# A change to a kernel

A Trainium2 kernel in raw Bass. Each change is traced through the code before it is run; then its result is given, and at the end why.

## The inputs

From the reference program:

~~~python
D_MODEL = 1024
BATCH = 1
SEQ = 512
DEPTH = 1
POOL_WINDOWS = (2, 4, 8, 16)
POOL_GROUPS = 4
POOL_GROUP_DIM = 128
POOL_WIDTH = POOL_GROUPS * POOL_GROUP_DIM
ATTN_HEADS = 8
ATTN_HEAD_DIM = 128
ATTN_WIDTH = ATTN_HEADS * ATTN_HEAD_DIM
KV_DIM = ATTN_HEAD_DIM
IDX_HEADS = 4
IDX_DIM = 64
TOPK_MAX = 256
Q_BLOCK = 128
N_BUCKETS = 32
MAX_DISTANCE = 128
N_MEM = 256
MEM_HEADS = 4
MEM_HEAD_DIM = 128
MEM_WIDTH = MEM_HEADS * MEM_HEAD_DIM
D_FF = -(-8 * D_MODEL // (3 * 256)) * 256
EPS = 1e-6
IN_SPLITS = (POOL_WIDTH, ATTN_WIDTH, KV_DIM, KV_DIM, IDX_HEADS * IDX_DIM, IDX_DIM, IDX_HEADS, D_MODEL, D_MODEL)
IN_WIDTH = sum(IN_SPLITS)
DEPTH_2 = 2
HEAD_DIM = 64
ATTN_WIDTH_2 = D_MODEL
N_Q_HEADS = ATTN_WIDTH_2 // HEAD_DIM
N_KV_HEADS = N_Q_HEADS // 4
Q_PER_KV = N_Q_HEADS // N_KV_HEADS
KV_WIDTH = N_KV_HEADS * HEAD_DIM
WINDOW = 128
ATTN_BLOCK = 128
D_INNER = D_MODEL
SSM_HEAD_DIM = 64
N_SSM_HEADS = D_INNER // SSM_HEAD_DIM
N_SSM_GROUPS = 2
D_STATE = 128
def setup_inputs(seed=0):
    out = dict(first_inputs(seed))
    for name, value in second_inputs(seed + 1).items():
        if name != "x":
            out[name + "_2"] = value
    return out
def setup_inputs(seed=0):
    import zlib
    import numpy as np
    out = dict(_drawn_inputs(seed))
    spreads = {}
    factors = {'norm_mix_post': 3.158,
     'pool_scale': 2.955,
     'norm_mem_pre': 3.69,
     'norm_mem_post': 3.562,
     'norm_ffn_pre': 3.335,
     'norm_ffn_post': 4.828,
     'conv_b_2': 7.653,
     'd_skip_2': 3.964,
     'ssm_norm_w_2': 24.552,
     'sinks_2': 4.912}
    for name, (base, spread) in spreads.items():
        noise = np.random.default_rng([zlib.crc32(name.encode()), seed]).standard_normal(out[name].shape)
        drawn = base * np.exp(spread * noise) if base else spread * noise
        out[name] = __import__('jax').numpy.asarray(drawn.astype(out[name].dtype))
    for name, factor in factors.items():
        out[name] = (out[name] * factor).astype(out[name].dtype)
    return out
~~~

## The kernel

This version passes the check below. Parts that the changes do not touch are left out, as marked.

~~~python
from contextlib import ExitStack
import numpy as np
import concourse.bass as bass
from concourse import mybir
F32 = mybir.dt.float32
F32R = mybir.dt.float32r
I32 = mybir.dt.int32
ALU = mybir.AluOpType
ACT = mybir.ActivationFunctionType
AX = mybir.AxisListType.X
P = 128
T = 512
# ... lines 13 to 52 left out
SIGNALS = (
# ... lines 54 to 57 left out
    "hi", "squared", "rstd", "copied", "relu", "rowed", "exped", "tanhed", "conv_begun",
    "lo", "summed", "scaled", "step", "indexed", "chosen", "masked", "evened", "moved", "gated", "updated",
    "convolved", "decay", "chunked", "merged",
)
class Memory:
    def __init__(self, nc, ctx, ins, out):
# ... lines 64 to 69 left out
        self.bank, self.unit = {}, {}
# ... lines 71 to 88 left out
        self.psum = [ctx.enter_context(nc.psum_tensor(f"bank{b}", [P, T], F32)) for b in range(8)]
# ... lines 90 to 112 left out
        self.vM = at("vM", Z + 4, [P, 2, T])
        self.qM = at("qM", Z + 8, [P, 4, T])
        self.PM = at("PM", Z + 57, [P, 2, 4 * NM])
        self.PMT = at("PMT", Z + 65, [P, 2, 2 * T])
        self.MAH = at("MAH", Z + 73, [P, 4, T], F32R)
        self.MAL = at("MAL", Z + 81, [P, 4, T], F32R)
# ... lines 119 to 229 left out
def tensor_program(e, m, s):
    psum = m.psum
    emptied = {}
    place = {"block": 0, "tile": 0}
    A_hi, A_lo = (lambda k: m.AH[:, k, :]), (lambda k: m.AL[:, k, :])
    def free(b):
        if b in emptied:
            e.wait_ge(*emptied[b])
    def product(o, hi, lo, nk, key, ks=None, cols=P, more=False, need=None, parts="hl"):
        for k in ks or range(nk):
# ... lines 240 to 245 left out
            if "h" in parts:
                w = e.matmul(o, wh, hi(k), start=k == 0, stop=False, skip_group_check=True)
                if b == 0 and u:
                    w.then_inc(*s["unit_read"].add(u - 1))
                w = e.matmul(o, wl, hi(k), start=False, stop=False, skip_group_check=True)
            if "l" in parts:
                w = e.matmul(o, wh, lo(k), start=False, stop=k == nk - 1, skip_group_check=True)
# ... lines 253 to 257 left out
    def next_bank():
        place["tile"] += 1
        return place["tile"] % 2
    def dense(hi, lo, nk, key, reader, n=T, at=None, **how):
        b = m.bank[key] = next_bank() if at is None else at
        free(b)
        product(psum[b][0:how.get("cols", P), 0:n], hi, lo, nk, key, **how)
        emptied[b] = s[reader](*key)
    def group(hi, lo, nk, keys, reader, stage, between=None, before=None):
        m.bank.update((key, 2 + i) for i, key in enumerate(keys))
        for k in range(nk):
            if before:
                before(k)
            e.wait_ge(*s["hi"](*stage, k))
            at = place["block"]
            for i, key in enumerate(keys):
                if k == 0:
                    free(2 + i)
                product(psum[2 + i][:, :], hi, lo, nk, key, ks=[k], more=True, parts="h")
# ... lines 277 to 279 left out
            e.wait_ge(*s["lo"](*stage, k))
            for i, key in enumerate(keys):
                product(psum[2 + i][:, :], hi, lo, nk, key, ks=[k], more=True, parts="l")
        for i, key in enumerate(keys):
            emptied[2 + i] = s[reader](*key)
    def mm(o, l, r, start, stop):
        return e.matmul(o, l, r, start=start, stop=stop, skip_group_check=True)
# ... lines 287 to 289 left out
    def keep_at_work(n):
        free(5)
        for i in range(n):
            mm(psum[5][:, 0:256], m.IDENT, m.CON[:, 0:256], True, True)
    def total(key, n=KD, nt=NT):
        e.wait_ge(*s["summed"](key, n - 2))
        free(7)
        for q in range(nt):
            mm(psum[7][:, q:q + 1], m.SUMS[:, q * P:(q + 1) * P], m.ONEC, q == 0, False)
        e.wait_ge(*s["squared"](key, n - 1))
        for q in range(nt):
            w = mm(psum[7][:, q:q + 1], m.SQ[:, (n - 1) % 2, q * P:(q + 1) * P], m.ONEC, False, True)
        w.then_inc(*s["total"].add(key))
        emptied[7] = s["step"](key, "v")
    def spread(key, slot, c=None, nt=NT):
        c = 36 + 8 * slot if c is None else c
        e.wait_ge(*s["step"](key, "root"))
        free(6)
        for q in range(nt):
            w = mm(psum[6][:, q * P:(q + 1) * P], m.ST[:, c + q:c + q + 1].to_broadcast([P, P]), m.IDENT, q == 0, True)
        w.then_inc(*s["spread"].add(key))
        emptied[6] = s["updated"]("x", key, KD - 1) if key in ("out", "memout", "down") else s["rstd"](key)
    def shifted_total(L, k):
        e.wait_ge(*s["updated"]("z", L, k))
        first = k == KD - 2
        if first:
            free(6)
        for q in range(NT):
            w = mm(psum[6][:, q:q + 1], m.X[:, k, q * P:(q + 1) * P], m.ONEC, first and q == 0, not first)
        if first:
            e.wait_ge(*s["summed"](("ln", L), k))
            free(7)
            src = m.SUMS
        else:
            w.then_inc(*s["total"].add("rest", L))
            emptied[6] = s["step"](("ln", L), "rest")
            e.wait_ge(*s["squared"](("ln", L), k))
            src = m.SQ[:, k % 2, :]
        for q in range(NT):
            w = mm(psum[7][:, q:q + 1], src[:, q * P:(q + 1) * P], m.ONEC, first and q == 0, not first)
        if not first:
            w.then_inc(*s["total"].add(("ln", L)))
            emptied[7] = s["step"](("ln", L), "v")
    def shifted_spread(L, b, c, made, reader):
        e.wait_ge(*s["step"](("ln", L), made))
        free(b)
        for q in range(NT):
            w = mm(psum[b][:, q * P:(q + 1) * P], m.ST[:, c + q:c + q + 1].to_broadcast([P, P]), m.IDENT, q == 0, True)
        w.then_inc(*s["spread"].add(("ln", L), b))
        emptied[b] = reader
    e.wait_ge(*s["zeros"]())
    for i in range(WARM):
        mm(psum[7][:, :], m.UP[:, 0, 0:P], m.UP[:, 0, 0:T], True, True)
# ... lines 343 to 352 left out
    emptied[2] = s["indexed"]("w")
    dense(A_hi, A_lo, KD, ("pool", 0), "scaled")
    e.wait_ge(*s["scaled"]("v"))
    free(5)
# ... lines 357 to 359 left out
    emptied[5] = s["copied"]("v")
    def index_scores(q, heads=range(4)):
# ... lines 362 to 364 left out
        for h in heads:
            half, b = slice(64 * (h % 2), 64 * (h % 2) + 64), 2 + h % 2
            free(b)
            mm(psum[b][:, 0:keys], m.qI[half, h // 2, q * P:(q + 1) * P], m.kI[half, 0:keys], True, True).then_inc(
                *s["scores"].add("index", q, h))
            emptied[b] = s["relu"](q, h)
    index_scores(1)
    for g in range(4):
        if g < 3:
            dense(A_hi, A_lo, KD, ("pool", g + 1), "scaled")
        if g == 0:
            free(4)
            mm(psum[4][0:8, 0:384], m.PAR[0:32, Q_TAB:Q_TAB + 8], m.CON[0:32, C_HOT:C_HOT + 384], True, True).then_inc(
                *s["rows"].add())
            emptied[4] = s["rowed"]()
    def poolgate(j):
        dense(A_hi, A_lo, KD, ("poolgate", j), "gated")
    def pool_part(j):
        dense(lambda k: m.BH[:, 4 + k, :], lambda k: m.BL[:, 4 + k, :], 4, ("a", j), "merged", more=j % 2 == 0,
              need=lambda k: e.wait_ge(*s["lo"]("mixed", k)))
    poolgate(0)
    index_scores(2, (0, 1))
    for g in range(4):
        e.wait_ge(*s["lo"]("pooled", g))
        dense(lambda k: m.BH[:, g, :], lambda k: m.BL[:, g, :], 1, ("mixed", g), "lo", more=g < 3)
# ... lines 390 to 397 left out
        poolgate(j + 1)
        pool_part(j)
        pool_part(j + 1)
    def query(h):
        dense(A_hi, A_lo, KD, ("q", h), "scaled")
    def logits(h):
        t = h % 2
        e.wait_ge(*s["scaled"]("q", h))
        for q, (b, c, last) in ((0, (2, 0, 0)), (2, (2, 128, 1)), (1, (3, 0, 1)), (3, (4, 0, 1))):
            keys = (q + 1) * P
            if c == 0:
                free(b)
            w = mm(psum[b][:, c:c + keys], m.qC[:, t, q * P:(q + 1) * P], m.kT[:, 0:keys], c == 0, True)
            if last:
                w.then_inc(*s["scores"].add("att", h, b))
        for b in (2, 3, 4):
            emptied[b] = s["masked"](h, b)
    def turn_probs(h):
        t = h % 2
        e.wait_ge(*s["evened"](h))
        for b, blocks in ((5, (0,)), (6, (1, 3)), (7, (2,))):
            free(b)
            c = 0
            for kb in blocks:
                for q in range(kb, NT):
                    w = turn(psum[b][:, c:c + P], m.PR[:, t, MASK_AT[q] + kb * P:MASK_AT[q] + (kb + 1) * P])
                    c += P
            w.then_inc(*s["turned"].add("att", h, b))
            emptied[b] = s["moved"](h) if b == 6 else s["copied"]("pt", h, b)
    def weigh_values(h):
        t, b = h % 2, next_bank()
        m.bank["att", h] = b
        e.wait_ge(*s["copied"]("pt", h, 7))
        e.wait_ge(*s["moved"](h))
        free(b)
        for kb in range(NT):
            w = mm(psum[b][:, kb * P:T], m.vTM[:, kb, :], m.PT[:, t, TURN_AT[kb]:TURN_AT[kb] + T - kb * P],
                   kb == 0, kb == NT - 1)
        w.then_inc(*s["values"].add("att", h))
        emptied[b] = s["lo"]("att", h)
    e.wait_ge(*s["copied"]("v"))
    def attgate(j):
        dense(A_hi, A_lo, KD, ("attgate", j), "gated", at=2 + j % 2 if j > 1 else None)
    query(0)
    attgate(0)
    logits(0)
    query(1)
    attgate(1)
    logits(1)
    query(2)
    turn_probs(0)
    weigh_values(0)
    logits(2)
    turn_probs(1)
    for h in range(3, 8):
        query(h)
        weigh_values(h - 2)
        logits(h)
        turn_probs(h - 1)
    attgate(2)
    weigh_values(6)
    turn_probs(7)
    attgate(3)
    weigh_values(7)
    for j in range(KD):
        dense(lambda k: m.BH[:, k, :], lambda k: m.BL[:, k, :], KD, ("b", j), "updated",
              need=lambda k: e.wait_ge(*s["lo"]("att", k)))
        if 0 < j < KD - 3:
            attgate(j + 3)
    group(A_hi, A_lo, KD, [("out", j) for j in range(4)], "copied", ("merged",))
    total("memrows", nt=2)
    for j in range(4, KD):
        dense(A_hi, A_lo, KD, ("out", j), "copied")
    total("out")
    spread("memrows", 0, c=48, nt=2)
    for j in range(4):
        dense(lambda k: m.MH[:, k, :], lambda k: m.ML[:, k, :], KD, ("km", j), "scaled", n=NM,
              need=lambda k: e.wait_ge(*s["lo"]("memrows", k)))
        if j == 1:
            spread("out", 1)
# ... lines 478 to 484 stand in the diff
        e.wait_ge(*split(m, s, u))
        for kk in range(2):
            k = 2 * v + kk
            for t in range(2):
                o, tk, w = psum[vb[t]][:, :], slice(t * P, (t + 1) * P), slice(kk * T, (kk + 1) * T)
                if k == 0:
                    free(vb[t])
                first = mm(o, m.MH[:, k, tk], m.WH[:, u % RING, w], k == 0, False)
                if kk == 0 and t == 0:
                    first.then_inc(*s["unit_read"].add(u - 1))
                mm(o, m.MH[:, k, tk], m.WL[:, u % RING, w], False, False)
                last = mm(o, m.ML[:, k, tk], m.WH[:, u % RING, w], False, k == KD - 1)
                if k == KD - 1:
                    last.then_inc(*s["tile"].add("vm", t))
                    emptied[vb[t]] = s["scaled"]("vm", t)
        place["block"] += BLOCKS
    def mem_logits(h):
        e.wait_ge(*s["scaled"]("qm", h))
        e.wait_ge(*s["scaled"]("km", 3))
        for q in range(NT):
            b = 2 + 2 * (h % 2) + q // 2
            if q % 2 == 0:
                free(b)
            w = mm(psum[b][:, (q % 2) * NM:(q % 2 + 1) * NM], m.qM[:, h, q * P:(q + 1) * P], m.kM[:, h, :],
                   q % 2 == 0, True)
            if q % 2:
                w.then_inc(*s["scores"].add("mem", h, q))
                emptied[b] = s["exped"]("mem", h, q)
    def mem_turn(h):
        t = h % 2
        e.wait_ge(*s["evened"]("mem", h))
        for b in range(2):
            free(b)
            for q in range(NT):
                w = turn(psum[b][:, q * P:(q + 1) * P], m.PM[:, t, q * NM + b * P:q * NM + (b + 1) * P])
            w.then_inc(*s["turned"].add("mem", h, b))
            emptied[b] = s["moved"]("mem", h) if b else s["copied"]("pmt", h)
    def mem_values(h):
# ... lines 523 to 533 stand in the diff
    mem_logits(0)
    value_unit(2)
    mem_logits(1)
    value_unit(3)
    mem_turn(0)
    mem_logits(2)
    mem_values(0)
    mem_turn(1)
    mem_logits(3)
    mem_values(1)
    mem_turn(2)
    def mem_head(k):
        if k == 2:
            mem_turn(3)
        elif k:
            mem_values(2 if k == 1 else 3)
    MA = (lambda k: m.MAH[:, k, :]), (lambda k: m.MAL[:, k, :])
    group(*MA, 4, [("memout", j) for j in range(4)], "copied", ("mematt",), before=mem_head)
    for j in range(4, KD):
        dense(*MA, 4, ("memout", j), "copied", more=j % 2 == 0)
    total("memout")
    keep_at_work(4)
    spread("memout", 1)
    keep_at_work(5)
    group(A_hi, A_lo, KD, [("gate", 0), ("up", 0), ("gate", 1), ("up", 1)], "scaled", ("ffn",),
          between=lambda: total("ffn"))
    spread("ffn", 0)
    for j in range(2, KF):
        dense(A_hi, A_lo, KD, ("gate", j), "scaled")
        dense(A_hi, A_lo, KD, ("up", j), "scaled")
    for j in range(KD):
        dense(lambda k: m.DH[:, k, :], lambda k: m.DL[:, k, :], KF, ("down", j), "copied",
              need=lambda k: e.wait_ge(*s["lo"]("d", k)))
    total("down")
    keep_at_work(4)
    spread("down", 1)
    keep_at_work(5)
    for L in range(2):
        def step_rates():
            b = m.bank["dt", L] = next_bank()
            free(b)
            u = place["block"] // BLOCKS
            e.wait_ge(*s[f"raw{u % RING}"](u))
            for k in range(KD):
                row = 64 * (k % 2)
                w = mm(psum[b][row:row + 64, :], m.RAW[:, u % RING, k * P:k * P + 64], m.X[:, k, :], k < 2, k >= KD - 2)
                if k == 0:
                    w.then_inc(*s["unit_read"].add(u - 1))
            w.then_inc(*s["tile"].add("dt", L))
            m.unit["dt", L] = u
            place["block"] += BLOCKS
            emptied[b] = s["scaled"]("dt", L)
        group(A_hi, A_lo, KD, [("xbc", L, j) for j in range(4)], "convolved", ("layer", L))
        step_rates()
        for i in range(2):
            dense(A_hi, A_lo, KD, ("kw", L, i), "copied")
        for i in range(2):
            dense(A_hi, A_lo, KD, ("vw", L, i), "copied")
        for j in range(4, 12):
            dense(A_hi, A_lo, KD, ("xbc", L, j), "convolved")
            if j == 4:
                for i in range(2):
                    e.wait_ge(*s["copied"]("vw", L, i))
                    free(3 + i)
                    for q in range(NT):
                        w = turn(psum[3 + i][:, q * P:(q + 1) * P], m.vWF[:, i, q * P:(q + 1) * P])
                    w.then_inc(*s["turned"].add("vw", L, i))
                    emptied[3 + i] = s["moved"]("vw", L, i)
            if j == 6:
                e.wait_ge(*s["decay"](L))
                free(2)
                for c in range(NT):
                    c16 = slice(16 * c, 16 * c + 16)
                    w = turn(psum[2][:, c16], m.dtF[0:16, c * P:(c + 1) * P])
                    w = turn(psum[2][:, 64 + 16 * c:80 + 16 * c], m.acF[0:16, c * P:(c + 1) * P])
                    w = mm(psum[2][:, 128 + 16 * c:144 + 16 * c],
                           m.acF[0:16, (c + 1) * P - 1:(c + 1) * P].to_broadcast([16, P]), m.IDENT[0:16, 0:16], True, True)
                w.then_inc(*s["turned"].add("dt", L))
                emptied[2] = s["moved"]("dt", L)
        e.wait_ge(*s["moved"]("vw", L, 1))
        def win_query(c, t):
            dense(A_hi, A_lo, KD, ("qw", L, c, t), "copied")
        def win_logits(c, t):
            e.wait_ge(*s["copied"]("qw", L, c, t))
            for q in (1, 2, 3, 0):
                for hh in range(2):
                    half = slice(64 * hh, 64 * hh + 64)
                    b, c0, n = 2 + 2 * hh + WIN_AT[q] // T, WIN_AT[q] % T, 256 if q else P
                    if c0 == 0:
                        free(b)
                    w = mm(psum[b][:, c0:c0 + n], m.qW[half, t, q * P:(q + 1) * P],
# ... lines 625 to 627 left out
            for hh in range(2):
                for b in (2 + 2 * hh, 3 + 2 * hh):
                    emptied[b] = s["masked"]("win", L, c, t, hh, b)
        def win_turn(c, t):
            for hh in range(2):
                pw = [m.PW[hh][:, WIN_AT[q]:WIN_AT[q] + (256 if q else P)] for q in range(NT)]
                e.wait_ge(*s["exped"]("win", L, c, t, hh))
                for kb in range(NT):
                    b, c0 = 2 + 2 * hh + kb // 2, (kb % 2) * 256
                    if c0 == 0:
                        free(b)
# ... lines 639 to 641 left out
                    if kb % 2:
                        w.then_inc(*s["turned"].add("win", L, c, t, hh, b))
                        emptied[b] = s["copied"]("pwt", L, c, t, hh, b)
        def win_weights(c, t):
            b = m.bank["winweight", L, c, t] = next_bank()
            e.wait_ge(*s["step"]("winweight", L, c, t))
            free(b)
            turn(psum[b][0:8, 0:P], m.ST[:, 48 + 8 * t:56 + 8 * t]).then_inc(*s["turned"].add("winweight", L, c, t))
            emptied[b] = s["moved"]("winweight", L, c, t)
        def win_values(c, t):
            e.wait_ge(*s["copied"]("pwt", L, c, t, 0, 3))
            e.wait_ge(*s["copied"]("pwt", L, c, t, 1, 5))
            free(6)
            for q in range(NT):
                for back in range(2 if q else 1):
                    for hh in range(2):
                        at = (q - 1) * 256 + P if back else q * 256
                        w = mm(psum[6][64 * hh:64 * hh + 64, q * P:(q + 1) * P],
# ... lines 660 to 662 left out
            emptied[6] = s["gated"]("win", L, c, t)
        def gate_half(c, t, part, b):
            if part == 0:
                m.bank["za", L, c, t] = b
                free(b)
            product(psum[b][:, :], A_hi, A_lo, KD, ("za", L, c, t), ks=range(4 * part, 4 * part + 4), more=part == 0)
            emptied[b] = s["gated"]("za", L, c, t)
        def chunk_begin(c):
            ck = slice(c * P, (c + 1) * P)
            b = m.bank["cb", L, c] = next_bank()
            free(b)
            for g in range(2):
                mm(psum[b][:, g * P:(g + 1) * P], m.bF[:, g, ck], m.cF[:, g, ck], g == 0, True)
# ... lines 676 to 678 left out
            emptied[b] = s["copied"]("bt", L, c)
        def chunk_x(c, g):
            b = m.bank["x", L, c, g] = next_bank()
            free(b)
# ... lines 683 to 685 left out
            emptied[b] = s["chunked"]("xdt", L, c, g)
        def chunk_state(c, g):
# ... lines 688 to 691 left out
            free(7)
            mm(psum[7][:, :], m.bT[:, c % 2, g, :], m.XDD[:, :], True, True).then_inc(*s["chunk"].add("state", L, c, g))
            emptied[7] = s["chunked"]("pv", L, c, g)
        def chunk_out(c, g):
            e.wait_ge(*s["chunked"]("mx", L, c, g))
            free(7)
            for h in range(8):
                hd = g * 8 + h
                o = psum[7][64 * (h % 2):64 * (h % 2) + 64, (h // 2) * P:(h // 2 + 1) * P]
                if c:
                    mm(o, m.PV[:, hd * 64:(hd + 1) * 64], m.CEX[:, h, :], h < 2, False)
                w = mm(o, m.XDT[:, hd * 64:(hd + 1) * 64], m.MX[:, h, :], h < 2 and c == 0, True)
            w.then_inc(*s["chunk"].add("y", L, c, g))
            emptied[7] = s["chunked"]("y", L, c, g)
# ... lines 706 to 709 left out
        for c in range(NT):
# ... lines 711 to 722 left out
            zb = next_bank()
# ... lines 724 to 729 left out
            zb = next_bank()
# ... lines 731 to 747 left out
        def two_tiles(ks):
            for k in ks:
                at = place["block"]
                for part in ("hi", "lo"):
                    e.wait_ge(*s[part]("layerout", L, k))
                    place["block"] = at
                    for i in range(2):
                        if k == 0 and part == "hi":
                            free(banks[i])
                        product(psum[banks[i]][:, :], O_hi, O_lo, 2 * KD, ("z", L, i), ks=[k], more=True, parts=part[0])
                        emptied[banks[i]] = s["updated"]("z", L, i)
# ... lines 759 to 765 left out
        def shift():
            e.wait_ge(*s["summed"]("z", L, KD - 3))
            free(6)
            mm(psum[6][:, :], m.CON[:, C_ONE:C_ONE + P], m.SUMS[:, :], True, True).then_inc(*s["total"].add("shift", L))
            emptied[6] = s["rstd"]("shift", L)
        for j, at, between in ((KD - 2, 4, shift), (KD - 1, 2 * KD - 4, lambda: shifted_total(L, KD - 2))):
            key = ("z", L, j)
            b = m.bank[key] = next_bank()
            free(b)
# ... lines 775 to 777 left out
            emptied[b] = s["updated"](*key)
# ... lines 779 to 785 left out
def scalar_program(e, m, s, n_units):
# ... lines 787 to 798 left out
    def copy(o, src, signal, *key, scale=1.0):
        e.activation(o, src, ACT.Copy, scale=scale).then_inc(*s[signal].add(*key))
# ... lines 801 to 806 left out
    def rstd(key, slot, nt=NT):
        e.wait_ge(*s["spread"](key))
        copy(m.RSTD[:, slot, 0:nt * P], m.psum[6][:, 0:nt * P], "rstd", key)
# ... lines 810 to 814 left out
    def x_group(stage, gain, update, first):
        for k in range(KD):
            e.wait_ge(*s["updated"]("x", update, k))
            copy(m.AH[:, k, :], m.X[:, k, :], "hi", stage, k, scale=gain(k))
            square(stage, k, m.X[:, k, :])
            feed_group(first, k)
    def project(stage, Y, j):
        e.wait_ge(*s["tile"](stage, j))
        square(stage, j, bank(stage, j))
        copy(Y[:, j, :], bank(stage, j), "copied", stage, j)
# ... lines 825 to 827 left out
    for k in range(KD):
# ... lines 829 to 831 left out
        copy(m.AH[:, k, :], m.X[:, k, :], "hi", "mix", k, scale=m.PAR[:, Q_MIXPRE + k:Q_MIXPRE + k + 1])
# ... lines 833 to 837 left out
    copy(m.vTM[:, :, :].rearrange("p a b -> p (a b)"), m.psum[5][:, :], "copied", "v")
# ... lines 839 to 849 left out
    for g in range(4):
        e.wait_ge(*s["step"]("pooled", g))
        copy(m.BH[:, g, :], m.UP[:, 1 + g % 2, 16:T + 16], "hi", "pooled", g)
        feed(m.unit["pool", g] + 4)
        if g == 0:
            e.wait_ge(*s["rows"]())
            copy(m.ROW[0:8, :], m.psum[4][0:8, 0:384], "rowed")
# ... lines 857 to 862 left out
    for g in range(4):
        e.wait_ge(*s["tile"]("mixed", g))
        copy(m.BH[:, 4 + g, :], bank("mixed", g), "hi", "mixed", g, scale=m.PAR[:, Q_PSCALE + g:Q_PSCALE + g + 1])
# ... lines 866 to 876 left out
        t = h % 2
        for q in (1, 2, 3, 0):
            pr = m.PR[:, t, MASK_AT[q]:MASK_AT[q] + (q + 1) * P]
            e.wait_ge(*s["step"]("max", h, q))
            e.activation(pr, pr, ACT.Exp, bias=m.ST[:, 4 * t + q:4 * t + q + 1],
                         accum_out=m.ST[:, 8 + 4 * t + q:9 + 4 * t + q]).then_inc(*s["exped"].add("att", h, q))
        feed(m.unit["q", h] + 3)
    def probs_out(h):
        for b, c, n in ((5, TURN_AT[0], 512), (7, TURN_AT[2], 256)):
            e.wait_ge(*s["turned"]("att", h, b))
            copy(m.PT[:, h % 2, c:c + n], m.psum[b][:, 0:n], "copied", "pt", h, b)
    def att_hi(h):
        e.wait_ge(*s["values"]("att", h))
        copy(m.BH[:, h, :], bank("att", h), "hi", "att", h)
    def att_gate(j):
        e.wait_ge(*s["gated"]("attgate", j))
        tanh(m.SQ[:, j % 2, :], m.SQ[:, j % 2, :], "attgate", j)
    att_gate(0)
    feed(m.unit["attgate", 0] + 3)
    for h in range(8):
        if h > 1:
            att_hi(h - 2)
        if h:
            probs_out(h - 1)
        exponents(h)
        if h == 0:
            att_gate(1)
            feed(m.unit["attgate", 1] + 3)
    att_hi(6)
    feed(m.unit["attgate", 2] + 3)
    probs_out(7)
    feed(m.unit["attgate", 2] + 4)
    att_hi(7)
    e.wait_ge(*s["lo"]("att", 7))
    e.dma_start(m.memX[:, :, :], m.ins["mem"]).then_inc(*s["mem"].add())
    feed(m.unit["b", 0] + 3)
    for j in range(2, KD):
        att_gate(j)
        feed(m.unit["b", j - 2] + 4)
    feed(m.unit["b", KD - 1] + 2)
    for k in range(KD):
        e.wait_ge(*s["step"]("merge", k))
        copy(m.AH[:, k, :], m.G[:, k, :], "hi", "merged", k, scale=0.5)
        if k > 5:
            feed(m.unit["b", KD - 1] + k - 3)
    first = m.unit["out", 0] - 3
    e.wait_ge(*s["mem"]())
    for k in range(KD):
        copy(m.MH[:, k, :], m.memX[:, k, :], "hi", "memrows", k, scale=m.PAR[:, Q_MEMKV + k:Q_MEMKV + k + 1])
        if k == 3:
            feed(first + 4)
    feed(first + 5)
    for k in range(KD):
        square("memrows", k, m.memX[:, k, :], nt=2)
    feed(first + 6)
    for j in range(KD):
        if j == 0:
            e.wait_ge(*s["total"]("memrows"))
        project("out", m.G, j)
        if j > 2:
            feed(m.unit["out", j] + (4 if j == 3 else 3))
    rstd("memrows", 0, nt=2)
    feed(m.unit["km", 0] + 3)
    feed(m.unit["km", 3] + 3)
    x_group("mem", lambda k: m.PAR[:, Q_MEMPRE + k:Q_MEMPRE + k + 1], "out", m.unit["qm", 0] - 3)
    rstd("mem", 0)
    vm = m.unit["qm", 0] + 1
    feed(vm + 3)
    def mem_exponents(h):
        t = h % 2
        e.wait_ge(*s["step"]("memmax", h))
        if h > 1:
            e.wait_ge(*s["turned"]("mem", h - 2, 1))
        for q in range(NT):
            b = 2 + 2 * t + q // 2
            e.activation(m.PM[:, t, q * NM:(q + 1) * NM], m.psum[b][:, (q % 2) * NM:(q % 2 + 1) * NM], ACT.Exp,
                         scale=ATT_SCALE, bias=m.ST[:, 4 * t + q:4 * t + q + 1],
                         accum_out=m.ST[:, 8 + 4 * t + q:9 + 4 * t + q]).then_inc(*s["exped"].add("mem", h, q))
    def mem_probs_out(h):
        e.wait_ge(*s["turned"]("mem", h, 0))
# ... lines 957 to 971 stand in the diff
    mem_probs_out(2)
    mem_hi(2)
    feed(vm + 7)
    mem_probs_out(3)
    mem_hi(3)
    feed(vm + 8)
    for j in range(KD):
        project("memout", m.G, j)
        if j in (3, 5):
            feed(m.unit["memout", j] + 4)
    x_group("ffn", lambda k: m.PAR[:, Q_FFNPRE + k:Q_FFNPRE + k + 1], "memout", m.unit["gate", 0] - 3)
    rstd("ffn", 0)
    feed(m.unit["gate", 0] + 4)
    def swish(j):
        e.wait_ge(*s["scaled"]("gate", j))
        tanh(m.SQ[:, j % 2, :], m.HG[:, j % 2, :], "gate", j)
    def d_hi(j):
        e.wait_ge(*s["scaled"]("up", j))
        copy(m.DH[:, j, :], m.HG[:, j % 2, :], "hi", "d", j, scale=0.5)
    swish(0)
    swish(1)
    d_hi(0)
    d_hi(1)
    for j in range(2, KF):
        swish(j)
        feed(m.unit["gate", j] + 3)
        d_hi(j)
        feed(m.unit["up", j] + 3)
    for j in range(KD):
        feed(m.unit["down", j] + 3)
        project("down", m.YF, j)
    for k in range(KD):
        e.wait_ge(*s["updated"]("x", "down", k))
        copy(m.AH[:, k, :], m.X[:, k, :], "hi", "layer", 0, k)
        feed_group(m.unit["down", KD - 1] + 1, k)
    for L in range(2):
        def begin(j):
            e.wait_ge(*s["tile"]("xbc", L, j))
            if j > 1:
                e.wait_ge(*s["step"]("conv", L, j - 2))
            e.activation(m.ACV[:, j % 2, :], bank("xbc", L, j), ACT.Identity,
                         scale=m.LPARS[:, L, L_CW + 4 * j + 3:L_CW + 4 * j + 4],
                         bias=m.LPARS[:, L, L_CB + j:L_CB + j + 1]).then_inc(*s["conv_begun"].add(L, j))
        def conv_gate(j):
            e.wait_ge(*s["convolved"]("xbc", L, j))
            tanh(m.TCV[:, j % 2, :], m.ACV[:, j % 2, :], "conv", L, j, scale=1.0)
        e.wait_ge(*s["step"]("lp", L))
        begin(0)
        feed(m.unit["dt", L] + 3)
        def key_value(name, o, i):
            e.wait_ge(*s["tile"](name, L, i))
            copy(o[:, i, :], bank(name, L, i), "copied", name, L, i)
            feed(m.unit[name, L, i] + 4)
        for j in range(1, 12):
            if j == 4:
                conv_gate(3)
                key_value("kw", m.kW, 1)
                e.wait_ge(*s["step"]("one more", L))
                e.activation(m.dtF[0:16, :], m.DTW[0:16, 2, :], ACT.Ln).then_inc(*s["exped"].add("log", L))
                key_value("vw", m.vWF, 0)
                key_value("vw", m.vWF, 1)
            begin(j)
            if 4 <= j < 11:
                feed(m.unit["xbc", L, j] + 4)
            if j == 3:
                key_value("kw", m.kW, 0)
            if j != 4:
                conv_gate(j - 1)
            if j == 2:
                feed(m.unit["dt", L] + 4)
            if j == 3:
                e.activation(m.ST[0:16, 56:57], m.LPARS[0:16, L, L_ALOG:L_ALOG + 1], ACT.Exp).then_inc(
                    *s["exped"].add("a", L))
                e.wait_ge(*s["step"]("abs", L))
                e.activation(m.DTW[0:16, 1, :], m.DTW[0:16, 1, :], ACT.Exp, scale=-1.0).then_inc(
                    *s["exped"].add("dt", L))
            if j == 9:
                e.wait_ge(*s["step"]("end", L))
                e.activation(m.TM[:, 3, :], m.TM[:, 3, :], ACT.Exp).then_inc(*s["exped"].add("end", L))
                e.activation(m.TM[:, 4, :], m.TM[:, 2, :], ACT.Exp).then_inc(*s["exped"].add("carry", L))
        conv_gate(11)
        feed(m.unit["xbc", L, 11] + 3)
        def win_query(c, t):
            e.wait_ge(*s["tile"]("qw", L, c, t))
            copy(m.qW[:, t, :], bank("qw", L, c, t), "copied", "qw", L, c, t)
            feed(m.unit["qw", L, c, t] + 3)
        def b_turned(c):
            e.wait_ge(*s["chunk"]("cb", L, c))
            e.wait_ge(*s["chunked"]("cbt", L, c))
            copy(m.bT[:, c % 2, :, :].rearrange("p a b -> p (a b)"), bank("cb", L, c)[:, 256:512], "copied", "bt", L, c)
# ... lines 1062 to 1070 left out
        def win_probs_out(c, t):
            for hh in range(2):
                for b, c0, n in ((2 + 2 * hh, 0, 512), (3 + 2 * hh, 512, 384)):
                    e.wait_ge(*s["turned"]("win", L, c, t, hh, b))
                    copy(m.PWT[hh][:, c0:c0 + n], m.psum[b][:, 0:n], "copied", "pwt", L, c, t, hh, b)
# ... lines 1076 to 1108 left out
        def out_hi(k):
# ... lines 1110 to 1112 left out
            copy(out_high(m, k), src, "hi", "layerout", L, k)
# ... lines 1114 to 1142 left out
        copy(m.RSTD[:, 0, :], m.psum[6][:, :], "rstd", "shift", L, scale=1.0 / ((KD - 2) * P))
# ... lines 1144 to 1150 left out
        copy(m.RSTD[:, 1, :], m.psum[6][:, :], "rstd", "rest", L)
        for k in range(KD):
# ... lines 1153 to 1155 left out
            if L == 0:
                e.wait_ge(*s["copied"]("ln", L, k))
                copy(m.AH[:, k, :], m.X[:, k, :], "hi", "layer", 1, k)
                feed_group(m.unit["z", 0, KD - 1] + 1, k)
def vector_program(e, m, s, n_units):
# ... lines 1161 to 1183 left out
    def low(o, src, hi, *key, scale=1.0):
        e.wait_ge(*s["hi"](*key))
        stt(o, src, scale, hi.bitcast(F32), ALU.mult, ALU.subtract).then_inc(*s["lo"].add(*key))
# ... lines 1187 to 1225 left out
    def x_lo(stage, base, k):
        low(m.AL[:, k, :], m.X[:, k, :], m.AH[:, k, :], stage, k, scale=m.PAR[:, base + k:base + k + 1])
# ... lines 1228 to 1301 left out
    for g, win in enumerate(POOL_WINDOWS):
# ... lines 1303 to 1320 left out
        low(m.BL[:, g, :], src[:, N0:N1], m.BH[:, g, :], "pooled", g)
# ... lines 1322 to 1325 left out
    for g in range(4):
        low(m.BL[:, 4 + g, :], bank("mixed", g), m.BH[:, 4 + g, :], "mixed", g,
# ... lines 1328 to 1379 left out
    def att_lo(h):
        low(m.BL[:, h, :], bank("att", h), m.BH[:, h, :], "att", h)
# ... lines 1382 to 1393 left out
    def merged_lo(k):
        low(m.AL[:, k, :], m.G[:, k, :], m.AH[:, k, :], "merged", k, scale=0.5)
# ... lines 1396 to 1410 left out
    feed(m.unit["q", 2] + 1)
    probs_out(0)
    normalise(1)
    feed(m.unit["q", 2] + 2)
    att_lo(0)
    masks(2)
    probs_out(1)
    maxima(2)
    for h in range(3, 8):
        query(h)
        feed(m.unit["q", h] + 2)
        normalise(h - 1)
        att_lo(h - 2)
        masks(h)
        probs_out(h - 1)
        maxima(h)
    normalise(7)
    att_lo(6)
    feed(m.unit["attgate", 2] + 3)
    probs_out(7)
    att_lo(7)
    feed(m.unit["attgate", 2] + 4)
    for j in range(KD):
        if j == 6:
            for k in range(3):
                merged_lo(k)
        merge(j)
        if j < KD - 2:
            att_gate(j + 2)
            feed(m.unit["b", j] + 3)
        elif j == KD - 2:
            feed(m.unit["b", KD - 1] + 2)
            for k in range(3, 6):
                merged_lo(k)
    for k in (6, 7):
        merged_lo(k)
        feed(m.unit["b", KD - 1] + k - 3)
    first = m.unit["out", 0] - 3
    for k in range(KD):
        low(m.ML[:, k, :], m.memX[:, k, :], m.MH[:, k, :], "memrows", k, scale=m.PAR[:, Q_MEMKV + k:Q_MEMKV + k + 1])
    feed(first + 5)
    for k in range(1, KD - 1):
        add_square("memrows", k, nt=2)
    feed(first + 6)
    inverse_root("memrows", 0, EPS1, nt=2, c=48)
    for k in range(1, KD - 1):
        add_square("out", k)
        if k > 2:
            feed(m.unit["out", k] + (4 if k == 3 else 3))
    inverse_root("out", 1, EPS1)
    feed(m.unit["out", KD - 1] + 3)
    e.wait_ge(*s["rstd"]("memrows"))
    for j in range(4):
        scaled(m.kM[:, j, :], bank("km", j)[:, 0:NM], "km", j, by=m.RSTD[:, 0, 0:NM])
        feed(m.unit["km", j] + 3)
    x_group("mem", Q_MEMPRE, "out", m.G, Q_MIXPOST, m.unit["qm", 0] - 3)
    vm = m.unit["qm", 0] + 1
    e.wait_ge(*s["rstd"]("mem"))
    for h in range(4):
        scaled(m.qM[:, h, :], bank("qm", h), "qm", h)
    def mem_logits(h):
        t = h % 2
        mx = ST[:, 4 * t:4 * t + 4]
        for q in (1, 3):
            e.wait_ge(*s["scores"]("mem", h, q))
            e.tensor_reduce(mx[:, q - 1:q + 1], m.psum[2 + 2 * t + q // 2][:, :].rearrange("p (a b) -> p a b", a=2), AX,
                            ALU.max, negate=True).then_inc(*step("memmaxes", h, q))
        after("memmaxes", h, 3)
        e.tensor_scalar(mx, mx, ATT_SCALE, None, ALU.mult, ALU.bypass).then_inc(*step("memmax", h))
    def mem_normalise(h):
        t = h % 2
        den = ST[:, 8 + 4 * t:12 + 4 * t]
        e.wait_ge(*s["exped"]("mem", h, 3))
        e.reciprocal(den, den).then_inc(*step("memweight", h))
        after("memweight", h)
        for q in range(NT):
            pr = m.PM[:, t, q * NM:(q + 1) * NM]
            i = e.tensor_scalar(pr, pr, den[:, q:q + 1], None, ALU.mult, ALU.bypass)
        i.then_inc(*s["evened"].add("mem", h))
    def mem_probs_out(h):
# ... lines 1491 to 1503 stand in the diff
    mem_probs_out(0)
# ... lines 1505 to 1512 stand in the diff
    mem_lo(1)
    mem_probs_out(2)
    mem_normalise(3)
    mem_lo(2)
    feed(vm + 7)
    mem_probs_out(3)
    mem_lo(3)
    feed(vm + 8)
    for k in range(1, KD - 1):
        add_square("memout", k)
        if k in (3, 5):
            feed(m.unit["memout", k] + 4)
    inverse_root("memout", 1, EPS1)
    x_group("ffn", Q_FFNPRE, "memout", m.G, Q_MEMPOST, m.unit["gate", 0] - 3)
    e.wait_ge(*s["rstd"]("ffn"))
    def gate(j):
        scaled(m.HG[:, j % 2, :], bank("gate", j), "gate", j)
    def up(j):
        hg = m.HG[:, j % 2, :]
        e.wait_ge(*s["tanhed"]("gate", j))
        stt(hg, m.SQ[:, j % 2, :], 1.0, hg, ALU.add, ALU.mult).then_inc(*step("swish", j))
        after("swish", j)
        e.tensor_tensor(hg, hg, R0, ALU.mult).then_inc(*step("swish scaled", j))
        if j > 1:
            feed(m.unit["gate", j] + 3)
        after("swish scaled", j)
        scaled(hg, bank("up", j), "up", j, by=hg)
        e.wait_ge(*s["scaled"]("up", j))
        low(m.DL[:, j, :], hg, m.DH[:, j, :], "d", j, scale=0.5)
        feed(m.unit["up", j] + 3 if j > 1 else m.unit["gate", 0] + 4)
    def layer_parameters():
        e.wait_ge(*s["lpar"]())
        for L in range(2):
            taps, sinks = m.LPARS[:, L, L_CW:L_CW + 60], m.LPARS[:, L, L_SINK:L_SINK + 16]
            e.tensor_scalar(taps, taps, 0.5, None, ALU.mult, ALU.bypass)
            e.tensor_copy(m.SINKB[:, L, :], sinks).then_inc(*step("sinks", L))
            after("sinks", L)
            e.tensor_scalar(sinks, sinks, -8.0, None, ALU.mult, ALU.bypass).then_inc(*step("lp", L))
    gate(0)
    gate(1)
    up(0)
    up(1)
    for j in range(2, KF):
        gate(j)
        up(j)
        if j == 3:
            layer_parameters()
    for k in range(KD):
        feed(m.unit["down", k] + 3)
        if 0 < k < KD - 1:
            add_square("down", k)
    inverse_root("down", 1, EPS1)
    e.wait_ge(*s["spread"]("down"))
    for k in range(KD):
        update("down", m.YF, Q_FFNPOST, k)
        low(m.AL[:, k, :], m.X[:, k, :], m.AH[:, k, :], "layer", 0, k)
        feed_group(m.unit["down", KD - 1] + 1, k)
    for L in range(2):
        LP = m.LPARS[:, L, :]
        def taps(j):
            acc, o = m.ACV[:, j % 2, :], bank("xbc", L, j)
            e.wait_ge(*s["conv_begun"](L, j))
            for tap in (2, 1, 0):
                d = 3 - tap
                c = L_CW + 4 * j + tap
                i = stt(acc[:, d:T], o[:, 0:T - d], LP[:, c:c + 1], acc[:, d:T], ALU.mult, ALU.add)
                if tap:
                    i.then_inc(*step("tap", L, j, tap))
                    after("tap", L, j, tap)
                else:
                    i.then_inc(*s["convolved"].add("xbc", L, j))
        def conv_out(j):
            dst = m.XS[:, j, :] if j < 8 else (m.bF[:, j - 8, :] if j < 10 else m.cF[:, j - 10, :])
            e.wait_ge(*s["tanhed"]("conv", L, j))
            stt(dst, m.TCV[:, j % 2, :], 1.0, m.ACV[:, j % 2, :], ALU.add, ALU.mult).then_inc(*step("conv", L, j))
        v, e1, u, t1 = (m.DTW[0:16, i, :] for i in range(4))
        dt, a16 = m.dtF[0:16, :], ST[0:16, 56:57]
        def decay_steps(n):
            if n == 0:
                stt(e1, v, -1.0, v, ALU.mult, ALU.max).then_inc(*step("abs", L))
# ... lines 1593 to 1788 left out
        def out_lo(k):
            low(m.OL[:, k, :], m.ATT[:, k, :] if k < KD else m.XS[:, k - KD, :], out_high(m, k), "layerout", L, k)
# ... lines 1791 to 1884 left out
        for j in range(KD + 1):
# ... lines 1886 to 1889 left out
            if L == 0 and j:
                low(m.AL[:, j - 1, :], m.X[:, j - 1, :], m.AH[:, j - 1, :], "layer", 1, j - 1)
# ... lines 1892 to 2048 left out
~~~

## The check

Each version is built for the chip and then run in the instruction-level simulator with its race detector on. The run must end, and the outputs must be finite and agree with the reference within bounds. A version can fail by a data race, a semaphore race, a deadlock, NaN or inf, wrong values, a read of memory that it has not written, or a refusal by the build. The simulator fills memory that was never written with NaN and refuses most reads of bytes that still belong to an earlier tile.

## Change 1, to the kernel above

~~~diff
--- before.py
+++ after.py
@@ -478,7 +478,7 @@
     keep_at_work(8)
     group(A_hi, A_lo, KD, [("qm", h) for h in range(4)], "scaled", ("mem",),
           between=lambda: total("mem"))
-    vb = [next_bank(), next_bank()]
+    vb = [7, 1]
     m.bank.update({("vm", 0): vb[0], ("vm", 1): vb[1]})
     def value_unit(v):
         u = place["block"] // BLOCKS
@@ -523,11 +523,12 @@
         e.wait_ge(*s["copied"]("pmt", h))
         e.wait_ge(*s["moved"]("mem", h))
         e.wait_ge(*s["scaled"]("vm", 1))
-        free(6)
+        o = 6 + h % 2
+        free(o)
         for b in range(2):
-            w = mm(psum[6][:, :], m.vM[:, b, h * P:(h + 1) * P], m.PMT[:, h % 2, b * T:(b + 1) * T], b == 0, b == 1)
+            w = mm(psum[o][:, :], m.vM[:, b, h * P:(h + 1) * P], m.PMT[:, h % 2, b * T:(b + 1) * T], b == 0, b == 1)
         w.then_inc(*s["values"].add("mem", h))
-        emptied[6] = s["lo"]("mematt", h)
+        emptied[o] = s["lo"]("mematt", h)
     value_unit(0)
     spread("mem", 0)
     value_unit(1)
@@ -957,15 +958,15 @@
         copy(m.PMT[:, h % 2, 0:T], m.psum[0][:, :], "copied", "pmt", h)
     def mem_hi(h):
         e.wait_ge(*s["values"]("mem", h))
-        copy(m.MAH[:, h, :], m.psum[6][:, :], "hi", "mematt", h)
+        copy(m.MAH[:, h, :], m.psum[6 + h % 2][:, :], "hi", "mematt", h)
     mem_exponents(0)
     feed(vm + 4)
     mem_exponents(1)
     mem_probs_out(0)
     feed(vm + 5)
     mem_exponents(2)
+    mem_probs_out(1)
     mem_hi(0)
-    mem_probs_out(1)
     feed(vm + 6)
     mem_exponents(3)
     mem_hi(1)
@@ -1491,13 +1492,13 @@
         e.wait_ge(*s["turned"]("mem", h, 1))
         e.tensor_copy(m.PMT[:, h % 2, T:2 * T], m.psum[1][:, :]).then_inc(*s["moved"].add("mem", h))
     def mem_lo(h):
-        low(m.MAL[:, h, :], m.psum[6][:, :], m.MAH[:, h, :], "mematt", h)
+        low(m.MAL[:, h, :], m.psum[6 + h % 2][:, :], m.MAH[:, h, :], "mematt", h)
     feed(vm + 3)
     mem_logits(0)
     mem_normalise(0)
     feed(vm + 4)
     mem_logits(1)
-    for t in range(2):
+    for t in (1, 0):
         e.wait_ge(*s["tile"]("vm", t))
         e.tensor_scalar(m.vM[:, t, :], bank("vm", t), ST[:, 48 + t:49 + t], None, ALU.mult, ALU.bypass).then_inc(
             *s["scaled"].add("vm", t))
@@ -1505,8 +1506,8 @@
     mem_normalise(1)
     mem_logits(2)
     feed(vm + 5)
+    mem_probs_out(1)
     mem_lo(0)
-    mem_probs_out(1)
     mem_normalise(2)
     mem_logits(3)
     feed(vm + 6)
~~~

### Trace

1. Hunks in order.
 - Tensor, `vb`: the vm accumulators move from two `next_bank()` results to PSUM banks 7 and 1.
 - Tensor, `mem_values`: the output bank becomes `o = 6 + h % 2`, and `free` and `emptied` follow it.
 - Scalar, `mem_hi`: reads bank `6 + h % 2`. `mem_probs_out(1)` now stands before `mem_hi(0)`.
 - Vector, `mem_lo`: reads bank `6 + h % 2`. The vm loop runs t = 1, then 0.
 - Vector: `mem_probs_out(1)` now stands before `mem_lo(0)`.

2. Does dropping two `next_bank()` calls shift later banks? It returns `place["tile"] % 2`, and two fewer increments keep the parity. The next caller in this stretch, `dense` for ("memout", 4), gets the same bank as before. `m.bank` is set to 7 and 1, and the vector side reads through `bank("vm", t)`, so it follows. Closed.

3. Is bank 7 free when value_unit(0) starts? `total("mem")`, run through `between`, is its last writer and sets `emptied[7] = s["step"](key, "v")`. At v=0, kk=0, t=0, k=0, `free(vb[0])` waits for that step before the `start` matmul. For t=1, `free(1)` waits for whatever reader last had bank 1 in the km stage (`scaled` of a km tile). The group of qm uses banks 2 to 5. Ordered.

4. Could that new wait deadlock? Value_unit(0) also gives `unit_read.add(u - 1)`, and now does so only after step ("mem","v"). The question is whether the vector engine needs that read count before it reaches the step. The body of its `x_group` and `feed_group` is left out. The ffn stage calls the same routine with the same form of first unit, `unit["gate", 0] - 3`. There `spread("ffn", 0)` directly follows the group and waits for `step(key, "root")`, before `dense(("gate", 2))` gives the corresponding `unit_read`. So that routine reaches the root without the next unit's first matmul, and the "v" step belongs to the same inverse root. The scalar's `feed(vm + 3)` and the vector's `feed(vm + 3)` come after rstd, hence after the root. No cycle.

5. Does anything touch bank 7 or 1 during the accumulation k = 0..7? Between value units the tensor program runs `spread("mem", 0)` (bank 6), `mem_logits(0)` (2, 3) and `mem_logits(1)` (4, 5). `keep_at_work(8)` precedes the group and uses bank 5. For the last trip, v=3, k=7, each tile gets its `tile` increment and `emptied[7]`, `emptied[1]` become scaled vm 0 and vm 1. The `start` flag at k=0 clears only the bank that is written, per the Trainium skill's page on PSUM. Clean.

6. The vm loop is reversed: `e.wait_ge(*s["scaled"]("vm", 1))` in `mem_values` used to imply both halves. Now vm 1 is scaled first, so this wait no longer covers `m.vM[:, 0, :]`, which b=0 reads. Is something else covering it? `mem_values(0)` also has `e.wait_ge(*s["moved"]("mem", h))`. That increment is on the vector `tensor_copy` in `mem_probs_out(0)`, which stands after both vm scalings in the vector program. The Trainium skill's PSUM page calls the VectorE queue strict FIFO and says that engine-attached updates fire on completion; the VectorE page adds that the next op does not start until the pipe empties. This is also the same kind of implication the old vm 1 wait gave for vm 0, one vector instruction standing for earlier ones. For h = 1 `free(7)` waits for vm 0 explicitly; for h = 2, 3 later `moved` counts cover it. Closed.

7. Turn banks. `mem_turn(0)` uses bank 0, whose last user is now the km stage with `scaled` as its reader, and bank 1, where `free(1)` waits for scaled vm 1. That scaling reads bank 1, so the first transpose into bank 1 follows it. The tile waits in reversed order (vm 1, then vm 0) only meet a smaller count second. Fine.

8. Output banks, traced by head:
 - h=0: bank 6, `free(6)` = rstd("mem"); then `emptied[6]` = lo 0.
 - h=1: bank 7, `free(7)` = scaled vm 0; then lo 1.
 - h=2: bank 6, waits lo 0. h=3: bank 7, waits lo 1.
 `low` waits `hi` of the same key before reading, so lo h implies that the scalar read of the bank is finished as well. Readers pick 6, 7, 6, 7 as the writer does. Afterwards `total("memout")` calls `free(7)`, waiting lo 3, and `spread("memout", 1)` calls `free(6)`, waiting lo 2. Covered.

9. Cycle check over the reordered programs. Tensor: turn 0, logits 2, values 0, turn 1, logits 3, values 1, turn 2. Scalar `mem_probs_out(1)` waits turned (1, 0). `mem_turn(1)` needs evened 1 (vector `mem_normalise(1)`, earlier), copied pmt 0 and moved 0, all earlier in their programs. Values 0 needs no hi or lo. Vector `mem_probs_out(1)` waits turned (1, 1), with the same support. Vector `mem_lo(0)` then waits hi 0, which the scalar issues after pmt 1. `mem_normalise(2)` needs exped 2, which precedes both in the scalar program. `mem_exponents(3)` needs memmax 3, reached after lo 0 and normalise 2. Nothing loops.

10. Tail: `mem_head(1)` runs values 2, needing lo 0, pmt 2 and moved 2. Scalar hi 1 needs values 1, issued before `mem_turn(2)`. `mem_head(2)` runs turn 3, needing evened 3; vector lo 1, move 2 and normalise 3 need values 1 (through hi 1), turn 2 and exped 3. `mem_head(3)` needs pmt 3, moved 3 and lo 1. The chain advances.

11. PMT halves: `mem_probs_out(1)` writes half 1 before hi 0, but turned (1, ·) is later on TensorE than values 0, and the first reader of half 1, values 1, waits for both copies. Half 0 is rewritten by head 2 only after turned 2, issued after values 0. TensorE matmuls complete in program order by the skill. The feeds of vm+5 and vm+6 keep their places around the swap, so the weight ring sees no new order.

12. Weighing: operands stay legal, since matmuls write PSUM, the scalar and vector engines read it, and no sizes change. The riskiest new access is the read of `m.vM[:, 0, :]` in `mem_values(0)` after the reversed loop; `e.wait_ge(*s["moved"]("mem", h))` closes it. The second risk, the added wait in front of value_unit(0), closes through the ffn stage's order. The forecast is a pass, with the unprinted feed helpers as the remaining doubt.

Verdict before the run: it passes the check (chance of passing: 90 in 100).

### Result

The version passed the check.

## Why change 1 passed

A near version failed with a data race:

~~~text
PsumBankConflict: PSUM bank conflict (core 0): Activation READ(bank6) and the earlier PE WRITE(bank6) both use PSUM bank 6, partitions 0-31, and nothing orders them: the earlier instruction is PE instruction #1716 and engine Activation is only synchronized with PE instructions through #1707.
Prior Instruction I-2291 :  PE Matmult out=[dt.float32@bank6_set:[[512, 128], [1, 512]]] in=[dt.float32r@WH_51_set+3584:[[4096, 128], [1, 512]], dt.float32r@ML_87_set+768:[[2048, 128], [1, 128]]] start_tensor_calc=False stop_tensor_calc=False tile_size=(128, 128) tile_position=(0, 0) 
[cut]
~~~

From that version to this one:

~~~diff
--- before.py
+++ after.py
@@ -479,5 +479,5 @@
     group(A_hi, A_lo, KD, [("qm", h) for h in range(4)], "scaled", ("mem",),
           between=lambda: total("mem"))
-    vb = [6, 7]
+    vb = [7, 1]
     m.bank.update({("vm", 0): vb[0], ("vm", 1): vb[1]})
     def value_unit(v):
@@ -1499,5 +1499,5 @@
     feed(vm + 4)
     mem_logits(1)
-    for t in range(2):
+    for t in (1, 0):
         e.wait_ge(*s["tile"]("vm", t))
         e.tensor_scalar(m.vM[:, t, :], bank("vm", t), ST[:, 48 + t:49 + t], None, ALU.mult, ALU.bypass).then_inc(
~~~

The weak place is a partial sum held open across other TensorE work. The calls run `value_unit(0)`, `spread("mem", 0)`, `value_unit(1)`, and `free(vb[t])` is called only at `k == 0`. `spread` writes `psum[6]`, and ScalarE's `rstd` then copies it out.

With `vb = [6, 7]`, tile 0 accumulated in that same bank. `value_unit(1)` resumed at k = 2 without waiting for `rstd("mem")`. The message fits: the PE write takes `ML` at offset 768 with a row of 2048. As elements that is k = 3, tile 0, so it is the last tile-0 matmul of `value_unit(1)`. The ScalarE reader is very likely the `rstd` copy, since the message cuts off before naming it. Adding an order alone would still leave the spread overwriting the partial sum.

`vb = [7, 1]` keeps bank 6 out of the accumulation. Bank 7 was last used by `total("mem")`, and `free(7)` waits for its "v" step. Bank 1 is next used by `mem_turn(0)`, after `value_unit(3)`. In between come only banks 6, 2, 3, 4 and 5. Bank 6 is next written in `mem_values(0)`, where `free(o)` waits for `rstd("mem")`.

The rule is in the message, and the Trainium skill's PSUM page agrees: two engines on one bank and quadrant must be ordered.

The trace in hindsight. Step 5 decided it: it lists every bank used between the value units and finds neither 7 nor 1. Step 8 adds that bank 6 is reused only after `rstd("mem")`. 

Step 4 rests on left-out lines, the vector `x_group` and the feed helpers, and argues from the order of the ffn stage; the pass settles in the simulator that the added wait on the "v" step makes no cycle. Step 6 leans partly on "the next op does not start until the pipe empties". The VectorE page qualifies this: an op that is not held starts earlier, and the drain is no visibility fence. The increment attached to the later copy on a FIFO queue carries that step; the pass shows the checker accepts it and settles nothing about the chip.

To carry over. When an accumulator that stays open across several calls is moved to another PSUM bank, list every bank written or read between its first and last matmul, including small helpers such as a broadcast, because `free` at the first trip does not protect the later ones.
